# A change to a kernel

A Trainium2 kernel in Tile. Each change is traced through the code before it is run; then its result is given, and at the end why.

## The inputs

From the reference program:

~~~python
D_MODEL = 1024
BATCH = 1
SEQ = 1024
DEPTH = 1
DEC_BATCH = 1
DEC_SEQ = 32
PAST_LEN = 256
CHUNK = 64
GLA_HEADS = 4
GLA_DK = 64
GLA_DV = 128
GLA_LR = 16
GLA_GATE_TAU = 16.0
GDN_HEADS = 4
GDN_DK = 128
GDN_DV = 128
CONV_W = 4
GLA_QK = GLA_HEADS * GLA_DK
GLA_V = GLA_HEADS * GLA_DV
GDN_QK = GDN_HEADS * GDN_DK
GDN_V = GDN_HEADS * GDN_DV
GDN_QKV = 2 * GDN_QK + GDN_V
D_MIX = GLA_V + GDN_V
IN_SIZES = (GLA_QK, GLA_QK, GLA_V, GLA_LR, GLA_V, GDN_QKV, GDN_HEADS, GDN_HEADS, GDN_V)
N_IN = GLA_QK * 2 + GLA_V * 2 + GLA_LR + GDN_QKV + 2 * GDN_HEADS + GDN_V
PEER_HEADS = 8
PEER_QDIM = 256
PEER_HALF = PEER_QDIM // 2
N_KEYS = 128
N_EXPERTS = N_KEYS * N_KEYS
PEER_TOPK = 16
PEER_BLOCK = 256
NORM_EPS = 1e-6
kernel_name = "hymba_gla_gdn_peer_stream_step"
_drawn_inputs = setup_inputs
def setup_inputs(seed: int = 0) -> dict:
    key = jax.random.key(seed)
    ks = jax.random.split(key, 24)
    f32 = jnp.float32
    nrm = lambda k, shape, scale: jax.random.normal(k, shape, f32) * scale
    dt = jnp.exp(jax.random.uniform(ks[12], (DEPTH, GDN_HEADS), f32, math.log(1e-3), math.log(1e-1)))
    return {
        "x_prompt": nrm(ks[0], (BATCH, SEQ, D_MODEL), 1.0),
        "x_sample": nrm(ks[1], (DEC_BATCH, DEC_SEQ, D_MODEL), 1.0),
        "state_gla": nrm(ks[2], (DEPTH, DEC_BATCH, GLA_HEADS, GLA_DK, GLA_DV), 0.1),
        "state_gdn": nrm(ks[3], (DEPTH, DEC_BATCH, GDN_HEADS, GDN_DK, GDN_DV), 0.1),
        "state_gdn_conv": nrm(ks[4], (DEPTH, DEC_BATCH, CONV_W - 1, GDN_QKV), 1.0),
        "norm_mix_w": 1.0 + nrm(ks[5], (DEPTH, D_MODEL), 0.02),
        "w_in": nrm(ks[6], (DEPTH, D_MODEL, N_IN), D_MODEL ** -0.5),
        "gla_w_gk2": nrm(ks[7], (DEPTH, GLA_LR, GLA_QK), GLA_LR ** -0.5),
        "gla_b_gk": nrm(ks[8], (DEPTH, GLA_QK), 0.1),
        "gla_norm_w": 1.0 + nrm(ks[9], (DEPTH, GLA_DV), 0.02),
        "gdn_conv_w": nrm(ks[10], (DEPTH, CONV_W, GDN_QKV), CONV_W ** -0.5),
        "gdn_a_log": jnp.log(jax.random.uniform(ks[11], (DEPTH, GDN_HEADS), f32, 1.0, 16.0)),
        "gdn_dt_bias": jnp.log(jnp.expm1(dt)),
        "gdn_norm_w": 1.0 + nrm(ks[13], (DEPTH, GDN_DV), 0.02),
        "w_out": nrm(ks[14], (DEPTH, D_MIX, D_MODEL), D_MIX ** -0.5),
        "norm_ffn_w": 1.0 + nrm(ks[15], (DEPTH, D_MODEL), 0.02),
        "peer_wq": nrm(ks[16], (DEPTH, D_MODEL, PEER_HEADS * PEER_QDIM), D_MODEL ** -0.5),
        "peer_k1": nrm(ks[17], (DEPTH, PEER_HEADS, N_KEYS, PEER_HALF), PEER_HALF ** -0.5),
        "peer_k2": nrm(ks[18], (DEPTH, PEER_HEADS, N_KEYS, PEER_HALF), PEER_HALF ** -0.5),
        "peer_u": nrm(ks[19], (DEPTH, N_EXPERTS, D_MODEL), D_MODEL ** -0.5),
        "peer_v": nrm(ks[20], (DEPTH, N_EXPERTS, D_MODEL), D_MODEL ** -0.5),
        "norm_final_w": 1.0 + nrm(ks[21], (D_MODEL,), 0.02),
    }
def setup_inputs(seed=0):
    import zlib
    import numpy as np
    out = dict(_drawn_inputs(seed))
    spreads = {}
    factors = {'gla_norm_w': 6.87,
     'gdn_norm_w': 7.304,
     'norm_ffn_w': 8.0,
     'peer_wq': 4.343,
     'peer_k1': 4.385,
     'peer_k2': 4.439,
     'peer_u': 4.698,
     'peer_v': 4.214,
     'norm_final_w': 2.745}
    for name, (base, spread) in spreads.items():
        noise = np.random.default_rng([zlib.crc32(name.encode()), seed]).standard_normal(out[name].shape)
        drawn = base * np.exp(spread * noise) if base else spread * noise
        out[name] = __import__('jax').numpy.asarray(drawn.astype(out[name].dtype))
    for name, factor in factors.items():
        out[name] = (out[name] * factor).astype(out[name].dtype)
    return out
~~~

## The kernel

This version passes the check below. Parts that the changes do not touch are left out, as marked.

~~~python
from contextlib import ExitStack, nullcontext
from itertools import chain
import numpy as np
import concourse.bass as bass
import concourse.tile as tile
from concourse import mybir
from concourse._compat import with_exitstack
from concourse.masks import make_identity
F32 = mybir.dt.float32
F32R = mybir.dt.float32r
I32 = mybir.dt.int32
U8 = mybir.dt.uint8
U16 = mybir.dt.uint16
# ... lines 14 to 17 left out
P = 128
D = 1024
KB = D // P
SEQ = 1024
DEC = 32
NT = SEQ // P
EPS = 1e-6
NEG = -3.0e38
TOPK = 16
NCAND = 50
LENS = [16, 8, 5, 4, 3, 2, 2, 2]
OFFS = [0, 16, 24, 29, 33, 36, 38, 40, 42, 43, 44, 45, 46, 47, 48, 49]
PROJ = [[0, "S"], [1, 2, 3], [4, 5, 6], [7]]
GROUPS = [[0], [1, "S"], [2, 3], [4, 5], [6, 7]]
# ... lines 32 to 45 stand in the diff
WDB = 3
# ... lines 47 to 53 stand in the diff
    return ap.to_broadcast(shape)
@with_exitstack
def layer_kernel(ctx: ExitStack, tc: tile.TileContext, A: dict):
    nc = tc.nc
    mm = nc.tensor.matmul
    const = ctx.enter_context(tc.tile_pool(name="const", bufs=1))
    dram = ctx.enter_context(tc.tile_pool(name="dram", bufs=1, space=bass.MemoryType.DRAM))
    psum = ctx.enter_context(tc.tile_pool(name="psum", bufs=1, space=bass.MemoryType.PSUM))
    gs = ctx.enter_context(tc.tile_pool(name="gs", bufs=1, side="right"))
    rctx = ExitStack()
    rt = rctx.enter_context(tc.tile_pool(name="rt", bufs=1))
    mctx = ExitStack()
    mc = mctx.enter_context(tc.tile_pool(name="mc", bufs=1))
    mx = mctx.enter_context(tc.tile_pool(name="mx", bufs=1))
    nbank = [0]
    def bank(name, stream=None):
        if stream is None:
            nbank[0] += 1
            stream = ("rt", "gla", "rt", "gla", "gdA", "gdB")[nbank[0] % 6]
        return psum.tile([P, 512], F32, name=name, tag=stream, bufs=1 if stream in ("gdA", "gdB") else 2)
# ... lines 74 to 84 left out
    nc.gpsimd.affine_select(out=tri, in_=tri, pattern=[[1, P]], base=0, channel_multiplier=-1,
                            compare_op=ALU.is_ge, fill=0.0)
    stc = mc.tile([P, P], F32, name="stc")
    nc.gpsimd.memset(stc, 1.0)
    nc.gpsimd.affine_select(out=stc, in_=stc, pattern=[[-1, P]], base=-1, channel_multiplier=1,
                            compare_op=ALU.is_ge, fill=0.0)
# ... lines 91 to 97 left out
    nc.vector.tensor_scalar(noffs, offs, -1.0, 1.0, op0=ALU.mult, op1=ALU.add)
# ... lines 99 to 102 left out
    def ntok(t):
        return DEC if t == "S" else P
    xres, h2d, xdram = {}, {}, {}
    MD = sum(ntok(t) for t in DENSE)
    dcol = {t: i * P for i, t in enumerate(DENSE)}
    h2Td = dram.tile([P, KB, MD], F32, name="h2Td")
    where, d_sm, d_qk, d_cv, d_tm = {}, [], [], [], []
    for g, ts in enumerate(PROJ):
# ... lines 111 to 113 left out
        d_sm.append(dram.tile([64, n], F32, name=f"d_sm{g}"))
        d_qk.append(dram.tile([P, 4, n], F32, name=f"d_qk{g}"))
        d_cv.append(dram.tile([P, 12, n], F32, name=f"d_cv{g}"))
        d_tm.append(dram.tile([3, n, 512], F32, name=f"d_tm{g}"))
    gd = dram.tile([P, P // CB, MD // GT, CB * GT], F32, name="gd")
    def rms_scale(x, n, pool):
        ss = pool.tile([P, 1], F32, name="rs_ss", bufs=3)
        if pool.name == "rt":
            junk = rt.tile([P, D], BF16, name="rs_junk", tag="T")
        elif pool.name == "dv":
            junk = dn.tile([P, D], BF16, name="rs_junk", tag="w", bufs=3)
        else:
            junk = gp.tile([P, D], F32, name="rs_junk", tag="vg", bufs=VB)
# ... lines 127 to 153 left out
    for g, ts in enumerate(PROJ):
        aA.append(mc.tile([P, len(ts), 4], F32, name=f"aA{g}"))
        egA.append(mc.tile([P, len(ts), 12], F32, name=f"egA{g}"))
        nrA.append(mc.tile([P, len(ts), 20], F32, name=f"nrA{g}"))
    def pieces(g):
        ts = PROJ[g]
        nf = sum(t != "S" for t in ts)
# ... lines 161 to 176 left out
        e = p1.tile(S3, F32, name="ge")
# ... lines 178 to 209 left out
    def project(g):
        tiles = PROJ[g]
        ni = len(tiles)
        N = (ni - 1) * P + ntok(tiles[-1])
        first, last = g == 0, g == len(PROJ) - 1
        sample = tiles[-1] == "S"
# ... lines 216 to 221 left out
        for t in tiles:
            x = rt.tile([P, D], F32, name="x", tag="xr", bufs=2)
            nc.sync.dma_start(x[:ntok(t)], A["xs"] if t == "S" else A["xp"][t * P:(t + 1) * P, :])
            xin.append(x)
            if t == tiles[0]:
                nmix = rt.tile([P, D], F32, name="nmix", tag="wqb", bufs=WQ)
                nc.sync.dma_start(nmix, bass.AP(tensor=A["nmix"].tensor, offset=A["nmix"].offset, ap=[[0, P], [1, D]]))
        direct = N < 2 * P
        if direct:
            hx = rt.tile([P, KB, N], F32, name="hx", tag="h2T") if first else p1.tile([P, KB, N], F32, name="hx", tag="hh")
        else:
            hh = p1.tile([P, KB, 3 * P], F32R, name="hh")
            hl = p1.tile([P, KB, 3 * P], F32R, name="hl")
        loads = [0]
        def chunk(src):
            loads[0] += 1
            own = ("w", "wqb", "wh", "wl")[loads[0] % 4] if first else "w"
            if own == "wqb":
                w = rt.tile(list(src.shape), F32, name="w", tag="wqb", bufs=WQ)
            else:
                w = p1.tile(list(src.shape), F32, name="w", tag=own, bufs=WB)
# ... lines 243 to 245 left out
            wh = p1.tile(list(src.shape), F32R, name="wh", tag="wh", bufs=WB)
            wl = p1.tile(list(src.shape), F32R, name="wl", tag="wl", bufs=WB)
            return split(wh, wl, w)
        for i, t in enumerate(tiles):
            n, x = ntok(t), xin[i]
            ss = p1.tile([P, 1], F32, name="ss", bufs=2)
            junk = rt.tile([P, D], BF16, name="rs_junk", tag="T")
            nc.scalar.activation(junk[:n], x[:n], AF.Square, accum_out=ss[:n])
            nc.scalar.activation(ss[:n], ss[:n], AF.Ln, bias=eps[:n], scale=1.0 / D)
            nc.scalar.activation(ss[:n], ss[:n], AF.Exp, scale=-0.5)
            nc.vector.scalar_tensor_tensor(x[:n], x[:n], ss[:n], nmix[:n], op0=ALU.mult, op1=ALU.mult)
# ... lines 257 to 268 left out
        def by_channel(src):
            p = pbank("pcm")
            for kh in range(2):
                w = chunk(src[kh])
                if direct:
                    for k in range(4):
                        mm(p[:, :N], w[:, k], hx[:, kh * 4 + k], start=kh + k == 0, stop=kh * 4 + k == KB - 1)
                    continue
                for a, b in ((w[0], hh), (w[0], hl), (w[1], hh)):
# ... lines 278 to 286 stand in the diff
            pk["gw"] = p1.tile([P, 2, P], F32, name="gw")
            for i, nm in enumerate(("glanw", "gdnnw")):
                nc.sync.dma_start(pk["gw"][:, i, :],
                                    bass.AP(tensor=A[nm].tensor, offset=A[nm].offset, ap=[[0, P], [1, P]]))
            pk["hist"] = p1.tile([P, 12, 3], F32, name="hist")
            nc.vector.memset(pk["hist"], 0.0)
            pk["tails"] = p1.tile([P, 12, 3], F32, name="tails")
            nc.sync.dma_start(pk["tails"], A["sconv"])
            pk["dtb"] = row_bcast("dtb", A["dtb"], 4, p1)
            nexa = pk["nexa"] = row_bcast("nexa", A["alog"], 4, p1)
# ... lines 297 to 304 stand in the diff
        yield None
# ... lines 306 to 312 stand in the diff
                n, o = ntok(t), i * P + (3 if t == "S" else 0)
                mm(pn[:n, i:i + 1], sq[:, o:o + n], ones[:, 0:1], start=True, stop=True)
            for i0, i1, n in pieces(g):
                nc.scalar.copy(ss[:n, i0:i1, b], pn[:n, i0:i1])
# ... lines 317 to 325 stand in the diff
                continue
            b = u - 4
            nf = N - DEC if sample else N
            L = N + 3 if sample else N
            ci = p1.tile([P, 3 * P + 3], F32, name="ci", bufs=1)
            nc.vector.tensor_copy(ci[:, 0:3], hist[:, b, :])
            nc.scalar.copy(ci[:, 3:3 + nf], p[:, :nf])
            nc.vector.tensor_copy(hist[:, b, :], ci[:, nf:nf + 3])
            if sample:
# ... lines 335 to 361 stand in the diff
            acc = [pbank("ptm") for _ in range((ni + 1) // 2)]
            ps = [acc[i // 2][:, (i % 2) * 256:(i % 2) * 256 + 256] for i in range(ni)]
            for kh in range(4):
                w = chunk(A["win_t"][u, kh])
                if direct:
                    for i, t in enumerate(tiles):
                        n = ntok(t)
                        for k in range(2):
                            mm(ps[i][:n], hx[:, kh * 2 + k, i * P:i * P + n], w[:, k],
                               start=kh + k == 0 and i % 2 == 0, stop=kh * 2 + k == KB - 1, skip_group_check=True)
                    yield None
                    continue
                for ws, hs in ((w[0], (hh, hl)), (w[1], (hh,))):
                    for i, t in enumerate(tiles):
                        n = ntok(t)
                        for k in range(2):
                            for h in hs:
                                mm(ps[i][:n], h[:, kh * 2 + k, i * P:i * P + n], ws[:, k],
                                   start=kh == 0 and k == 0 and ws is w[0] and h is hh and i % 2 == 0,
                                   stop=ws is w[1] and kh * 2 + k == KB - 1, skip_group_check=True)
                yield None
            os = []
            for i, t in enumerate(tiles):
                n = ntok(t)
                o = p1.tile([P, 256], F32, name="o", bufs=OB)
                nc.scalar.activation(o[:n], ps[i][:n], AF.Silu if c else AF.Copy)
                os.append(o)
            if c:
                mixer_tables()
            for i, (t, o) in enumerate(zip(tiles, os)):
                n = ntok(t)
                if c:
                    o3 = o[:n].rearrange("p (h e) -> p h e", h=2)
                    nc.vector.tensor_tensor(o3, o3, bc(gw[:n, c - 1, None, :], [n, 2, P]), op=ALU.mult)
                nc.sync.dma_start(d_tm[g][c, i * P:i * P + n, hf * 256:(hf + 1) * 256], o[:n])
            yield None
        if sample:
            nc.sync.dma_start(A["o_conv_s"], tails)
        if last:
            nc.sync.dma_start(A["o_conv_p"], hist)
    def inputs(t):
        n = ntok(t)
        g, c0 = where[t][0], where[t][1] * P
        sml = mtile([64, n], "sml", bufs=2)
        nc.sync.dma_start(sml, d_sm[g][:, c0:c0 + n])
        nc.vector.memset(sml[32:33], 1.0)
        qk = mtile([P, 4, n], "qk", bufs=2)
        nc.sync.dma_start(qk, d_qk[g][:, :, c0:c0 + n])
        cv = mtile([P, 12, n], "cv", bufs=2)
        nc.sync.dma_start(cv, d_cv[g][:, :, c0:c0 + n])
        mixT[t] = rt.tile([P, KB, n], F32, name="mixT", tag="mixS" if t == "S" else "mixT", bufs=1 if t == "S" else 3)
        return gdn_free(t, cv), gla(t, qk, sml[:33])
    def by_token(t, c):
        n = ntok(t)
        g, c0 = where[t][0], where[t][1] * P
        x = mx.tile([P, 512], F32, name=f"tm{c}", tag="tm", bufs=TM)
        nc.sync.dma_start(x[:n], d_tm[g][c, c0:c0 + n, :])
        return x
    def mtile(shape, name, tag=None, bufs=1):
        return mx.tile(shape, F32, name=name, tag=tag or name, bufs=bufs)
    def out_proj(tiles):
        for t in tiles:
            xres[t] = rt.tile([P, D], F32, name="xr", bufs=2)
            nc.sync.dma_start(xres[t][:ntok(t)], A["xs"] if t == "S" else A["xp"][t * P:(t + 1) * P, :])
        for half in range(8):
            w = rt.tile([P, KB, P], F32, name="wch", tag="wqb", bufs=WQ)
            nc.sync.dma_start(w, A["wout"][half])
# ... lines 429 to 436 left out
        for t in tiles:
            n = ntok(t)
            xdram[t] = dram.tile([n, D], F32, name=f"xd_{t}")
            nc.sync.dma_start(xdram[t], xres[t][:n])
    def route(tiles):
        offs = {}
        N = 0
# ... lines 444 to 447 left out
        nffn = rt.tile([P, D], F32, name="nffn", tag="wqb", bufs=WQ)
        nc.sync.dma_start(nffn, bass.AP(tensor=A["nffn"].tensor, offset=A["nffn"].offset, ap=[[0, P], [1, D]]))
        for t in tiles:
            n = ntok(t)
            r = rms_scale(xres[t][:n], n, rt)
            h2 = xres[t]
            nc.vector.scalar_tensor_tensor(h2[:n], h2[:n], r[:n], nffn[:n], op0=ALU.mult, op1=ALU.mult)
            transpose_rows(h2T, offs[t], h2, n, stream="rt")
            if t in DENSE:
                nc.sync.dma_start(h2Td[:, :, dcol[t]:dcol[t] + n], h2T[:, :, offs[t]:offs[t] + n])
            else:
                h2d[t] = dram.tile([n, D], F32, name=f"h2d_{t}")
                nc.sync.dma_start(h2d[t], h2[:n])
        vt = {t: rt.tile([P, 16, 16], F32, name="vt", bufs=2) for t in tiles}
        it = {t: rt.tile([P, 16, 16], U16, name="it", bufs=2) for t in tiles}
        for b in range(16):
            w = rt.tile([P, KB + 1, P], F32, name="wqb", tag="wqb", bufs=WQ)
            nc.sync.dma_start(w, A["wq"][b])
# ... lines 466 to 469 left out
            nc.scalar.copy(qb, p[:, :N])
            ps = bank("psc", "rt")
            for i, t in enumerate(tiles):
                n = ntok(t)
                mm(ps[:n, i * P:(i + 1) * P], qb[:, offs[t]:offs[t] + n], w[:, KB, :], start=True, stop=True)
            for i, t in enumerate(tiles):
                n = ntok(t)
                sc = rt.tile([P, P], F32, name="sc", bufs=2)
                nc.scalar.copy(sc[:n], ps[:n, i * P:(i + 1) * P])
                sc2 = rt.tile([P, P], F32, name="sc2", bufs=2)
                nc.vector.max(vt[t][:n, b, 0:8], sc[:n])
                nc.vector.max_index(it[t][:n, b, 0:8], vt[t][:n, b, 0:8], sc[:n])
                nc.vector.match_replace(sc2[:n], vt[t][:n, b, 0:8], sc[:n], NEG)
                nc.vector.max(vt[t][:n, b, 8:16], sc2[:n])
                nc.vector.max_index(it[t][:n, b, 8:16], vt[t][:n, b, 8:16], sc2[:n])
            yield None
            if tiles == GROUPS[0] and (b + 1) % (16 // SP0) == 0:
                h = (b + 1) // 2
                yield from select(tiles[0], vt[tiles[0]], it[tiles[0]], h - 8 // SP0, h)
        if tiles != GROUPS[0]:
            chosen.extend((t, vt[t], it[t]) for t in tiles)
    def routing(tiles):
        yield from out_proj(tiles)
        yield from route(tiles)
    def gla(t, qk, glrT):
# ... lines 495 to 497 left out
        if t == "S":
            S = mtile([P, 2, P], "s1_S", tag="w1k", bufs=8)
            nc.sync.dma_start(S, A["sgla"].rearrange("(c two) d e -> (two d) c e", two=2))
        else:
            S = S1["P"]
# ... lines 503 to 507 left out
        nc.vector.scalar_tensor_tensor(la[:n], xg[:n], -1.0, xg[:n], op0=ALU.mult, op1=ALU.min)
# ... lines 509 to 519 left out
        nc.vector.tensor_tensor(qe, qk[:, 0:2], eG, op=ALU.mult)
# ... lines 521 to 527 left out
        nc.vector.tensor_tensor(kd[:n], kd[:n], pk[:n, :256], op=ALU.mult)
# ... lines 529 to 531 left out
        for lv in range(-1, n.bit_length() - 1):
            if lv < 0:
                qh, kh = qk[:, 0:2], qk[:, 2:4]
            else:
# ... lines 536 to 544 left out
                kh = mtile([P, 2, n], "kh", tag="w1k", bufs=8)
                for c in range(2):
                    nc.vector.tensor_tensor(out=qh[:, c].rearrange("p (b x) -> p b x", x=s),
                                            in0=qk[:, c].rearrange("p (b x) -> p b x", x=2 * s)[:, :, s:],
                                            in1=E4[:, c, :, s:], op=ALU.mult)
                nc.vector.tensor_tensor(kh, qk[:, 2:4], E, op=ALU.mult)
            pa = [bank("pga0", st), bank("pga1", st)]
            w = n if lv < 0 else n // 2
            for h in range(4):
                c, r = h // 2, (h % 2) * 64
                mm(pa[h % 2][:n, c * w:(c + 1) * w], kh[r:r + 64, c, :], qh[r:r + 64, c, :], start=True, stop=True)
# ... lines 556 to 566 left out
        for h in range(4):
            c, r = h // 2, (h % 2) * 64
            mm(oh[h], qe[r:r + 64, c, :], S[r:r + 64, c, :], start=True, stop=False)
# ... lines 570 to 578 left out
        for c in range(2):
            nc.vector.scalar_tensor_tensor(S[:, c, :], S[:, c, :], eG[:, c, n - 1:n], pS[:, c * P:(c + 1) * P],
                                           op0=ALU.mult, op1=ALU.add)
        if t == "S":
            nc.sync.dma_start(A["o_gla_s"].rearrange("(c two) d e -> (two d) c e", two=2), S)
        transpose_rows(mixT[t], 0, mix, n, halves=[0], stream=st)
    def head_norm(n, o, rq, gate, mix=None):
        which = "A" if rq is None else "B"
# ... lines 587 to 593 stand in the diff
            nc.vector.tensor_tensor(ss[:n], ss[:n], rq[:n, 4:8], op=ALU.mult)
        nc.scalar.activation(ss[:n], ss[:n], AF.Ln, bias=eps[:n], scale=1.0 / 128)
        nc.scalar.activation(ss[:n], ss[:n], AF.Exp, scale=-0.5)
        if rq is not None:
            nc.vector.tensor_tensor(ss[:n], ss[:n], rq[:n, 0:4], op=ALU.mult)
        for h in range(4):
            nc.vector.scalar_tensor_tensor(mix[:n, h * P:(h + 1) * P], o[h],
                                           ss[:n, h:h + 1], gate[:n, h * P:(h + 1) * P],
                                           op0=ALU.mult, op1=ALU.mult)
        return mix
    def gdn_free(t, cv):
# ... lines 605 to 616 left out
        nc.vector.tensor_tensor(out=dec[:n], in0=dec[:n], in1=bc(tri[:n, None, :n], [n, 4, n]), op=ALU.mult)
# ... lines 618 to 623 left out
        for h in range(4):
            nc.vector.scalar_tensor_tensor(LT[:n, h, :], pc[:n, h * n:(h + 1) * n], br2[:n, h:h + 1],
                                           dec[:n, h, :], op0=ALU.mult, op1=ALU.mult)
# ... lines 627 to 631 left out
        nc.vector.tensor_tensor(QK[:n], pq[:n, :4 * n].rearrange("p (h t) -> p h t", h=4), dec[:n], op=ALU.mult)
# ... lines 633 to 638 left out
        for lv in range(nlv):
            if lv == 0:
                ML = mtile([P, 4, n], "ML", tag="w2k", bufs=W2)
                nc.vector.tensor_tensor(ML[:n], LT[:n], bc(lm0[:n, None, :n], [n, 4, n]), op=ALU.mult)
# ... lines 643 to 650 left out
            p1 = bank("pi1", st)
# ... lines 652 to 674 left out
    def gdn_state(t):
        n = ntok(t)
        if t == "S":
            S = mx.tile([P, 4, P], F32, name="s2_S", tag="w2k", bufs=W2)
            nc.sync.dma_start(S, A["sgdn"].rearrange("h d e -> d h e"))
        else:
            S = S2["P"]
# ... lines 682 to 691 left out
        pv = bank("pdv", "gdB")
# ... lines 693 to 695 left out
        nc.vector.tensor_tensor(vy[:n], pv[:n].rearrange("p (h d) -> p h d", h=4),
                                bc(nr[:n, 8:12, None], [n, 4, P]), op=ALU.mult)
        yield None
        p = bank("pks", "gdB")
        for h in range(4):
            mm(p[:n, h * P:(h + 1) * P], cv[:, 4 + h, :], S[:, h, :], start=True, stop=True)
        ry = vy
        for h in range(4):
            nc.vector.scalar_tensor_tensor(ry[:n, h, :], p[:n, h * P:(h + 1) * P], eg[:n, h:h + 1], vy[:n, h, :],
                                           op0=ALU.mult, op1=ALU.subtract)
        yield None
        py = bank("py", "gdB")
        for h in range(4):
            mm(py[:n, h * P:(h + 1) * P], XT[:n, h, :], ry[:n, h, :], start=True, stop=True)
        z = mx.tile(H4, F32, name="z", tag="w2k", bufs=W2)
        nc.vector.tensor_tensor(z[:n], py[:n].rearrange("p (h d) -> p h d", h=4), bc(nbr2[:n, :, None], [n, 4, P]),
                                op=ALU.mult)
        zd = mx.tile(H4, F32, name="zd", tag="w2k", bufs=W2)
        nc.vector.tensor_tensor(out=zd[:n], in0=z[:n], in1=bc(eg[:n, 4:8, None], [n, 4, P]), op=ALU.mult)
        yield None
        p = bank("pqs", "gdB")
        for h in range(4):
            mm(p[:n, h * P:(h + 1) * P], cv[:, h, :], S[:, h, :], start=True, stop=True)
        o = mx.tile([P, 512], F32, name="od", tag="w2k", bufs=W2)
        o3 = o.rearrange("p (h d) -> p h d", h=4)
        nc.vector.tensor_tensor(o3[:n], p[:n].rearrange("p (h d) -> p h d", h=4), bc(eg[:n, 0:4, None], [n, 4, P]),
                                op=ALU.mult)
# ... lines 723 to 731 left out
        for h in range(4):
            nc.vector.scalar_tensor_tensor(S[:, h, :], S[:, h, :], eg[:, 8 + h:9 + h], p[:, h * P:(h + 1) * P],
                                           op0=ALU.mult, op1=ALU.add)
        yield None
        if t == "S":
            nc.sync.dma_start(A["o_gdn_s"].rearrange("h d e -> d h e"), S)
# ... lines 738 to 740 left out
    def select(t, vt, it, h0=0, h1=8):
        n, H = ntok(t), h1 - h0
# ... lines 743 to 745 left out
        ca = rt.tile([P, 8, NCAND], F32, name="ca")
        for q in range(8):
            ln, of = LENS[q], OFFS[q]
            nc.vector.tensor_tensor(ca[:n, :H, of:of + ln], bc(v4[:, :, 0, q:q + 1], [n, H, ln]),
                                    v4[:, :, 1, 0:ln], op=ALU.add)
        nc.vector.tensor_tensor(ca[:n, :H, 42:50], v4[:, :, 0, 8:16], bc(v4[:, :, 1, 0:1], [n, H, 8]), op=ALU.add)
        scv = rt.tile([P, 8, 16], F32, name="scv")
        pos = rt.tile([P, 8, 16], U16, name="pos")
        yield None
        for h in range(H):
            ca2 = rt.tile([P, NCAND], F32, name="ca2", bufs=2)
            nc.vector.max(scv[:n, h, 0:8], ca[:n, h, :])
            nc.vector.max_index(pos[:n, h, 0:8], scv[:n, h, 0:8], ca[:n, h, :])
            nc.vector.match_replace(ca2[:n], scv[:n, h, 0:8], ca[:n, h, :], NEG)
            nc.vector.max(scv[:n, h, 8:16], ca2[:n])
            nc.vector.max_index(pos[:n, h, 8:16], scv[:n, h, 8:16], ca2[:n])
            if h % 2:
                yield None
        sc = scv[:n, :H]
        posf = rt.tile([P, 8, 16], F32, name="posf")[:n, :H]
        nc.vector.tensor_copy(posf, pos[:n, :H])
        S3 = [n, H, 16]
        M = rt.tile([P, 15, P], U8, name="M")[:n, :, :H * 16]
        for q in range(15):
            nc.scalar.activation(M[:, q, :], posf.rearrange("p h k -> p (h k)"), AF.Relu, bias=noffs[:n, q:q + 1])
        M4 = M.rearrange("p q (h k) -> p q h k", h=H)
        yield None
        if h0 == 0:
            pool = rt if t in DENSE else gs
            picked[t] = [rt.tile([P, P], U16, name="i1", bufs=len(DENSE)), rt.tile([P, P], U16, name="i2", bufs=len(DENSE)),
# ... lines 776 to 778 left out
        base = rt.tile([P, 8, 16], F32, name="base")[:n, :H]
# ... lines 780 to 783 left out
                nc.vector.copy_predicated(base, M4[:, q - 1], bc(offs[:n, q - 1:q, None], S3))
            if q % 4 == 0:
                yield None
        nc.vector.tensor_tensor(base, posf, base, op=ALU.subtract)
        q2 = rt.tile([P, 8, 16], U16, name="q2")[:n, :H]
        nc.vector.scalar_tensor_tensor(q2, posf, float(OFFS[8]), base, op0=ALU.is_lt, op1=ALU.mult)
        T = rt.tile([P, 8, 16, 8], U16, name="T")[:n, :H]
        nc.scalar.copy(T, bc(i4[:, :, 1, None, 0:8], [n, H, 16, 8]))
        for w in (8, 4, 2, 1):
            bit = rt.tile([P, 8, 16], U16, name="bit", bufs=2)[:n, :H]
            nc.vector.tensor_scalar(bit, q2, w, None, op0=ALU.bitwise_and)
            nc.vector.copy_predicated(T[:, :, :, 0:w], bc(bit[:, :, :, None], [n, H, 16, w]),
                                      bc(i4[:, :, 1, None, 8:16], [n, H, 16, 8]) if w == 8 else T[:, :, :, w:2 * w])
        nc.scalar.copy(i2, T[:, :, :, 0])
        if t not in DENSE:
            row_numbers(t, hs)
        yield None
        nc.vector.tensor_tensor(g3, sc, bc(sc[:, :, 0:1], S3), op=ALU.subtract)
        nc.scalar.activation(g3, g3, AF.Exp)
        gsum = rt.tile([P, 8], F32, name="gsum")[:n, :H]
        nc.vector.tensor_reduce(out=gsum, in_=g3, axis=AX.X, op=ALU.add)
        nc.vector.reciprocal(gsum, gsum)
        nc.vector.tensor_tensor(g3, g3, bc(gsum[:, :, None], S3), op=ALU.mult)
        yield None
        if h1 == 8:
            sel[t] = picked[t] if t in DENSE else prepare_rows(t)
    def selecting(wait=False):
        while chosen or (wait and running[0]):
            if chosen:
                yield from select(*chosen.pop(0))
            else:
                yield None
# ... lines 816 to 818 left out
    def gate_matrix(t):
        i1, i2, gate = sel[t]
# ... lines 821 to 825 left out
        for i, x in enumerate((ff[:n, 0, :], ff[:n, 1, :], gate[:n])):
# ... lines 827 to 859 left out
    def dense(hp):
        M = MD
        vrows = A["v"].rearrange("(a b) d -> b a d", b=P)
        for j in range(P // CB):
# ... lines 864 to 866 left out
            ws, vs = [], []
            for b in range(CB):
# ... lines 869 to 889 left out
                vx = dv.tile([P, D], F32, name="vx", tag="vx", bufs=4)
                nc.sync.dma_start(vx, vrows[blk])
                vh = dv.tile([P, D], F32R, name="vh", bufs=CB)
                vl = dv.tile([P, D], F32R, name="vl", bufs=CB)
                vs.append(split(vh, vl, vx))
            if j == 0:
                acc = [dv.tile([P, D], F32, name=f"acc{t}") for t in DENSE]
                for t, a in zip(DENSE, acc):
                    nc.sync.dma_start(a, xdram[t])
            for ti in range(len(DENSE)):
                for half in range(2):
# ... lines 901 to 903 left out
                    for b in range(CB):
                        mm3(p, [x[:, ts_] for x in ws[b]], [x[:, cs] for x in vs[b]], b == 0, b == CB - 1)
                    nc.vector.tensor_tensor(acc[ti][:, cs], acc[ti][:, cs], p, op=ALU.add)
        nf = dv.tile([P, D], F32, name="nfD", tag="vx", bufs=4)
        load_nfin(nf)
        for t, a in zip(DENSE, acc):
            final_norm(a, dv, nf)
            nc.sync.dma_start(A["yp"][t * P:(t + 1) * P, :], a)
    def load_nfin(dst):
        nc.sync.dma_start(dst, bass.AP(tensor=A["nfin"].tensor, offset=A["nfin"].offset, ap=[[0, P], [1, D]]))
    def final_norm(x, pool, nf):
        r = rms_scale(x, P, pool)
        nc.vector.scalar_tensor_tensor(x, x, r, nf, op0=ALU.mult, op1=ALU.mult)
    def idx_of(ap):
        return bass.IndirectOffsetOnAxis(ap=ap, axis=0)
    def row_numbers(t, hs):
        if hs.start == 0:
            picked[t] += [rt.tile([P, P], F32, name="ef"), gs.tile([P, P], I32, name="ei", bufs=NG)]
        i1, i2, _, ef, ei = [x[:ntok(t), hs.start * 16:hs.stop * 16] for x in picked[t]]
        nc.vector.scalar_tensor_tensor(ef, i1, 128.0, i2, op0=ALU.mult, op1=ALU.add)
        nc.vector.tensor_copy(ei, ef)
    def prepare_rows(t):
        _, _, gate, ef, ei = picked[t]
        n = ntok(t)
        eiT = gs.tile([P, P], I32, name="eiT", bufs=NG)
# ... lines 929 to 931 left out
        if t == "S":
            ei, gate = spread(ei, "eiS", I32), spread(gate, "gateS", F32)
        return ei, eiT, gate
    def spread(x, name, dtype):
        y = gs.tile([P, DEC], dtype, name=name)
# ... lines 937 to 939 left out
    def u_phase(t, ei, eiT, gate):
        act = gs.tile([P, P], F32, name="act", bufs=2)
        h2 = ge.tile([P, D], F32, name="h2", bufs=1)
        slots = DEC if t == "S" else P
        if t == "S":
            for c in range(4):
                nc.sync.dma_start(h2[c * DEC:(c + 1) * DEC], h2d[t])
# ... lines 947 to 965 stand in the diff
                    cs = slice(c * DEC, (c + 1) * DEC)
                    mm(pw[cs, :DEC], act[:, :DEC], ident[:, cs], start=True, stop=True, tile_position=(0, c * DEC))
            else:
                nc.tensor.transpose(pw[:, :P], act, ident)
            nc.scalar.copy(wT[:, :ntok(t)], pw[:, :ntok(t)])
        ready[t] = eiT, wT
    def v_phase(t, more):
        eiT, wT = ready[t]
        pv = [bank("pv0", "pv"), bank("pv1", "pv")]
        ns = ntok(t) // 4
        W4 = wT[:, :ntok(t)].rearrange("p (c r) -> p c r", c=4)
        for r in range(ns):
            wd = gp.tile([P, 4, 32], F32, name="wd", bufs=WDB)
            nc.vector.scalar_tensor_tensor(wd, bc(iota128[:, None, :32], [P, 4, 32]), float(r),
                                           bc(W4[:, :, r:r + 1], [P, 4, 32]), op0=ALU.is_equal, op1=ALU.mult)
            vs = []
            for c in range(4):
                tok = c * ns + r
                own = (r * 4 + c) % (VB + UB + 1)
                if more and own >= VB:
                    g = (ge if own < VB + UB else gp).tile([P, D], F32, name="ug", bufs=UB if own < VB + UB else 1)
                else:
                    g = gp.tile([P, D], F32, name="vg", bufs=VB)
                nc.gpsimd.indirect_dma_start(out=g, out_offset=None, in_=A["v"],
                                             in_offset=idx_of(eiT[:, tok:tok + 1]))
                vs.append(g)
                yield None
            def product(half, c):
                return mm(pv[half][c * 32:(c + 1) * 32, :], wd[:, c, :], vs[c][:, half * 512:(half + 1) * 512],
# ... lines 995 to 999 left out
        x = gp.tile([P, D], F32, name="xf", tag="vg", bufs=VB)
        if t == "S":
# ... lines 1002 to 1009 left out
        nf = gp.tile([P, D], F32, name="nf", tag="vg", bufs=VB)
        load_nfin(nf)
        final_norm(x, gp, nf)
        if t == "S":
            for c in range(4):
                nc.sync.dma_start(A["ys"][c * ns:(c + 1) * ns], x[c * 32:c * 32 + ns])
        else:
            nc.sync.dma_start(A["yp"][t * P:(t + 1) * P, :], x)
    def urgent(gen):
        while True:
            with tc.high_priority():
                if next(gen, 0) == 0:
                    return
            yield None
    def some(gen, n, pace=1):
        while n is None or n > 0:
            for _ in range(pace):
                if next(gen, 0) == 0:
                    return
            n = n and n - 1
            yield None
    def values(t, more):
        return urgent(v_phase(t, more))
    def weave(*gens):
        gens = [g for g in gens if g is not None]
        while gens:
# ... lines 1036 to 1041 stand in the diff
    ge = ctx.enter_context(tc.tile_pool(name="ge", bufs=1, side="right", reuse_waits="tile"))
    weave(project(0))
    lmt = mc.tile([P, 7, P], BF16, name="lmt")
    lm0 = mc.tile([P, P], F32, name="lm0")
    lmw = mc.tile([P, P], F32, name="lmw", tag="eps2")
    lmu = mc.tile([P, 8, P], U8, name="lmu")
    nc.gpsimd.memset(lmt, 1.0)
    for i in range(7):
# ... lines 1050 to 1053 left out
        for dst, pats in ((lm, (([[-2 * s, nb], [0, 2], [0, s]], 0, 1),
# ... lines 1055 to 1060 left out
            for pat, base, cm in pats:
                nc.gpsimd.affine_select(out=v, in_=v, pattern=pat, base=base, channel_multiplier=cm,
                                        compare_op=ALU.is_ge, fill=0.0)
# ... lines 1064 to 1067 left out
    nc.sync.dma_start(gk2[:16], A["gk2"])
    nc.sync.dma_start(gk2[32:33], A["bgk"])
    S1, S2 = {}, {}
    S1["P"] = mc.tile([P, 2, P], F32, name="s1_P")
    S2["P"] = mc.tile([P, 4, P], F32, name="s2_P")
    nc.gpsimd.memset(S1["P"], 0.0)
    nc.gpsimd.memset(S2["P"], 0.0)
    sel, picked, mixT = {}, {}, {}
    gdn_pending = {}
    behind, chosen = iter(()), []
    projects = {g: project(g) for g in range(1, len(PROJ))}
    done = set()
    def finished(t):
        done.add(t)
# ... lines 1082 to 1112 stand in the diff
    gx = rctx.enter_context(tc.tile_pool(name="gx", bufs=1, reuse_waits="tile"))
    dn = ctx.enter_context(tc.tile_pool(name="dn", bufs=1, side="right", reuse_waits="tile"))
    running = [True]
    gms = chain(*(gate_matrix(t) for t in GORD[:GN]))
    weave(selecting(True), chain(behind, mark_end()), gms)
    weave(selecting(), chain(gms, *(gate_matrix(t) for t in GORD[GN:])))
    hp = dense_in()
# ... lines 1120 to 1128 stand in the diff
            gla_norm_w, gdn_conv_w, gdn_a_log, gdn_dt_bias, gdn_norm_w, w_out, norm_ffn_w, peer_wq, peer_k1,
            peer_k2, peer_u, peer_v, norm_final_w):
    w = np.asarray(w_in)[0]
    edges = np.cumsum([0, 256, 256, 512, 16, 512, 1536, 4, 4, 512])
    gq, gk, gv, glr, gg, dqkv, da, db, dz = [w[:, a:b] for a, b in zip(edges[:-1], edges[1:])]
    def rows(m):
        return m.reshape(KB, P, m.shape[1]).transpose(1, 0, 2)
    wc = np.concatenate([gq, gk, dqkv, gv, gg, dz], 1)
    wsm = np.zeros((D, P), w.dtype)
    wsm[:, 0:16], wsm[:, 36:40], wsm[:, 40:44] = glr, da, db
    def parts(m, k):
        return rows(m).reshape(P, KB // k, k, m.shape[1]).transpose(1, 0, 2, 3)
    win_c = np.stack([parts(wc[:, i:i + P], 4) for i in range(0, 2048, P)])
    win_t = np.stack([parts(wc[:, i:i + 256], 2) for i in range(2048, 3584, 256)])
# ... lines 1143 to 1146 left out
    return dict(
# ... lines 1148 to 1151 left out
        win_c=win_c, win_t=win_t, win_s=parts(wsm, 4),
# ... lines 1153 to 1155 left out
        wout=np.stack([rows(wo[:, i:i + P]) for i in range(0, D, P)]),
        wq=np.stack([np.concatenate([rows(wqm[:, b * P:(b + 1) * P]), k12[:, b:b + 1]], 1) for b in range(16)]),
        ut=np.asarray(peer_u)[0].reshape(P, P, KB, P).transpose(1, 3, 2, 0),
        u=np.asarray(peer_u)[0], v=np.asarray(peer_v)[0])
def kernel(**inputs):
    import concourse.bacc as bacc
    from concourse.bass_utils import run_bass_kernel_spmd
    nc = bacc.Bacc("TRN2", target_bir_lowering=False, num_devices=1)
    arrays, A = {}, {}
    for name, a in prepare(**inputs).items():
        a = np.ascontiguousarray(a)
        arrays[name] = a
        A[name] = nc.dram_tensor(name, a.shape, mybir.dt.from_np(a.dtype), kind="ExternalInput").ap()
    for name, shape in OUTS.items():
        A[name] = nc.dram_tensor(name, shape, F32, kind="ExternalOutput").ap()
    with tile.TileContext(nc, schedule_with_timeline_sim=True) as tc:
        layer_kernel(tc, A)
# ... lines 1173 to 1177 left out
~~~

## The check

Each version is built for the chip and then run in the instruction-level simulator with its race detector on. The run must end, and the outputs must be finite and agree with the reference within bounds. A version can fail by a data race, a semaphore race, a deadlock, NaN or inf, wrong values, a read of memory that it has not written, or a refusal by the build. The simulator fills memory that was never written with NaN and refuses most reads of bytes that still belong to an earlier tile. Tile gives a tile its slot at its first write; tiles of one tag take their slots in the order in which the code first writes them, while other ready work may be reordered; a deadlock over slots is found when the kernel is built.

## Change 1, to the kernel above

~~~diff
--- before.py
+++ after.py
@@ -32,14 +32,12 @@
 DENSE = [2, 3, 4, 5]
 CB = 4
 OB = 2
-ORDER = [0, "S", 1, 2, 3, 4, 5, 6, 7]
-COMING = {1: [1], 3: [2], 4: [3]}
-AT_ONCE = [0, 1]
-BGN = [0, 0, 0, 0, 14, 14, 14, 14, 14, 14]
+BGN = 14
 GORD = [2, 3, 4, 5]
 GN = 2
 WB = 2
 WQ = 3
+LAG = 2
 UB = 3
 VB = 5
 NG = NT + 1 - len(DENSE)
@@ -47,7 +45,7 @@
 EARLY = [0, "S", 1]
 SP0 = 2
 W2 = 10
-GATHERS = [([0, "S", 1], []), ([], [0]), ([6], ["S", 1]), ([7], [6]), ([], [7])]
+GATHERS = [([], [0]), ([6], ["S", 1]), ([7], [6]), ([], [7])]
 TM = 4
 GT = 32
 def bc(ap, shape):
@@ -278,9 +276,11 @@
                     for k in range(4):
                         mm(p[:, :N], a[:, k], b[:, kh * 4 + k, :N], start=b is hh and a is w[0] and kh + k == 0,
                            stop=a is w[1] and kh * 4 + k == KB - 1)
+                if kh == 0:
+                    yield None
             return p
         def row_tile():
-            return p1.tile([P, 3 * P], F32, name="row", bufs=3)
+            return p1.tile([P, 2, 3 * P], F32, name="row", bufs=2)
         if first:
             cw = pk["cw"] = p1.tile([P, 12, 4], F32, name="cw")
             nc.sync.dma_start(cw, A["convw"])
@@ -297,8 +297,8 @@
             nc.scalar.activation(nexa, nexa, AF.Exp)
             nc.vector.tensor_scalar(nexa, nexa, -1.0, None, op0=ALU.mult)
         cw, gw, hist, tails = pk["cw"], pk["gw"], pk["hist"], pk["tails"]
-        p = by_channel(A["win_s"])
-        row = row_tile()
+        p = yield from by_channel(A["win_s"])
+        row = row_tile()[:, 0]
         nc.scalar.copy(row[:64, :N], p[:64, :N])
         nc.sync.dma_start(d_sm[g], row[:64, :N])
         ib = frame_gates(g, p1, row, pk["dtb"], pk["nexa"])
@@ -306,7 +306,6 @@
         ss = p1.tile([P, ni, 8], F32, name="ssn")
         if sample:
             nc.vector.memset(ss, 1.0)
-        rows = []
         def norms(b, sq):
             pn = bank("pn", "rt")
             for i, t in enumerate(tiles):
@@ -317,9 +316,9 @@
             if b == 7:
                 frame_norms(g, p1, ss, ib)
         for u in range(16):
-            p = by_channel(A["win_c"][u])
+            p = yield from by_channel(A["win_c"][u])
             if u < 4:
-                row = row_tile()
+                row = row_tile()[:, 0]
                 nc.scalar.activation(row[:, :N], p[:, :N], AF.Copy, scale=0.125 if u < 2 else 1.0)
                 nc.sync.dma_start(d_qk[g][:, u, :], row[:, :N])
                 yield None
@@ -335,27 +334,26 @@
                 nc.vector.tensor_copy(ci[:, nf + 3:nf + 6], tails[:, b, :])
                 nc.scalar.copy(ci[:, nf + 6:L + 3], p[:, nf:N])
                 nc.vector.tensor_copy(tails[:, b, :], ci[:, L:L + 3])
-            row = row_tile()
+            if b % 2 == 0:
+                pair = row_tile()
+            row = pair[:, b % 2]
             nc.scalar.activation(row[:, :L], ci[:, 0:L], AF.Copy, scale=cw[:, b, 0:1])
             for i in range(1, 4):
                 nc.vector.scalar_tensor_tensor(row[:, :L], ci[:, i:i + L], cw[:, b, i:i + 1], row[:, :L],
                                                op0=ALU.mult, op1=ALU.add)
-            rows.append((b, row))
-            if len(rows) < 2:
-                yield None
+            yield None
+            if b % 2 == 0:
                 continue
-            for _, row in rows:
-                nc.scalar.activation(row[:, :L], row[:, :L], AF.Silu)
+            nc.scalar.activation(pair[:, :, :L], pair[:, :, :L], AF.Silu)
             mixer_tables()
-            for b, row in rows:
+            for j in range(2):
                 if b < 8:
                     sq = p1.tile([P, 3 * P], F32, name="sq", bufs=1)
-                    nc.scalar.activation(sq[:, :L], row[:, :L], AF.Square)
-                    norms(b, sq)
-                nc.sync.dma_start(d_cv[g][:, b, 0:nf], row[:, 0:nf])
-                if sample:
-                    nc.sync.dma_start(d_cv[g][:, b, nf:], row[:, nf + 3:L])
-            rows = []
+                    nc.scalar.activation(sq[:, :L], pair[:, j, :L], AF.Square)
+                    norms(b - 1 + j, sq)
+            nc.sync.dma_start(d_cv[g][:, b - 1:b + 1, 0:nf], pair[:, :, 0:nf])
+            if sample:
+                nc.sync.dma_start(d_cv[g][:, b - 1:b + 1, nf:], pair[:, :, nf + 3:L])
             yield None
         for u in range(6):
             c, hf = divmod(u, 2)
@@ -587,7 +585,7 @@
         if mix is None:
             mix = mx.tile([P, 512], F32, name="mix")
         ss = mx.tile([P, 4], F32, name="hn_ss" + which, bufs=1)
-        junk = mx.tile([P, P], F32, name="hn_junk" + which)
+        junk = mx.tile([P, P], BF16, name="hn_junk" + which)
         for h in range(4):
             nc.scalar.activation(junk[:n], o[h], AF.Square, accum_out=ss[:n, h:h + 1])
         if rq is not None:
@@ -947,19 +945,24 @@
         else:
             nc.sync.dma_start(h2, h2d[t])
         yield None
-        for k in range(slots):
-            e = t in EARLY or k % 4 < 3
-            g = (ge if e else gp).tile([P, D], F32, name="ug", bufs=UB if e else 1)
-            nc.gpsimd.indirect_dma_start(out=g, out_offset=None, in_=A["u"], in_offset=idx_of(ei[:, k:k + 1]))
-            nc.vector.scalar_tensor_tensor(g, g, 1.0, h2, op0=ALU.mult, op1=ALU.mult,
-                                           accum_out=act[:, k:k + 1])
+        rows = []
+        for k in range(slots + LAG):
+            if k >= LAG:
+                g = rows.pop(0)
+                nc.vector.scalar_tensor_tensor(g, g, 1.0, h2, op0=ALU.mult, op1=ALU.mult,
+                                               accum_out=act[:, k - LAG:k - LAG + 1])
+            if k < slots:
+                e = t in EARLY or k % 4 < 3
+                g = (ge if e else gp).tile([P, D], F32, name="ug", bufs=UB if e else 1)
+                nc.gpsimd.indirect_dma_start(out=g, out_offset=None, in_=A["u"], in_offset=idx_of(ei[:, k:k + 1]))
+                rows.append(g)
             yield None
         with tc.high_priority():
             nc.scalar.activation(act[:, :slots], act[:, :slots], AF.Gelu_apprx_tanh)
             if t in EARLY:
                 mixer_tables()
             nc.vector.tensor_tensor(act[:, :slots], act[:, :slots], gate[:, :slots], op=ALU.mult)
-            wT = gs.tile([P, P], F32, name="wT", bufs=3)
+            wT = gs.tile([P, P], F32, name="wT", bufs=2)
             pw = bank("pw", "pv")
             if t == "S":
                 for c in range(4):
@@ -1036,6 +1039,21 @@
             for g in list(gens):
                 if next(g, 0) == 0:
                     gens.remove(g)
+    def together(*gens):
+        gens = [g for g in gens if g is not None]
+        while gens:
+            for g in list(gens):
+                if next(g, 0) == 0:
+                    gens.remove(g)
+            yield None
+    def alongside(main, *fill):
+        due = [0.0] * len(fill)
+        for _ in main:
+            for i, (g, pace) in enumerate(fill):
+                due[i] += pace
+                while due[i] >= 1:
+                    due[i] -= 1
+                    next(g, None)
     ready = {}
     p1ctx = ExitStack()
     p1 = p1ctx.enter_context(tc.tile_pool(name="p1", bufs=1))
@@ -1082,31 +1100,45 @@
         return [g for g in GROUPS if t in g and done.issuperset(g)]
     def frames_of(g):
         weave(some(projects[g], len(PROJ[g])))
+    def early_rows():
+        for t in EARLY:
+            while t not in sel:
+                yield None
+            yield from u_phase(t, *sel[t])
+    rows_u = early_rows()
+    def route_now(g):
+        return chain(routing(g), selecting())
     frames_of(1)
-    last = None
-    for k in range(len(ORDER) + 1):
-        cur = ORDER[k] if k < len(ORDER) else None
-        parts = [selecting(), some(behind, BGN[k]), chain(*(projects[g] for g in COMING.get(k, [])))]
-        if last is not None:
-            parts.append(gdn_state(last))
+    alongside(together(*inputs(0)), (projects[1], 0.8))
+    short = chain(together(*inputs("S")), gdn_state("S"))
+    alongside(chain(gdn_state(0), route_now(GROUPS[0])), (projects[1], 0.7), (short, 0.2))
+    finished(0)
+    alongside(together(projects[1], short), (rows_u, 1))
+    finished("S")
+    frames_of(2)
+    alongside(together(*inputs(1)), (projects[2], 1), (rows_u, 1.5))
+    nxt = inputs(2)
+    alongside(chain(gdn_state(1), route_now(GROUPS[1])), (projects[2], 0.7), (together(*nxt), 0.4), (rows_u, 1))
+    finished(1)
+    last = 2
+    left = together(*nxt)
+    for k in range(3, NT + 1):
+        cur = k if k < NT else None
+        parts = [selecting(), some(behind, BGN)]
+        if k == 3:
+            alongside(together(left, projects[2]), (rows_u, 1))
+            frames_of(3)
+            parts.append(projects[3])
+        parts.append(gdn_state(last))
         if cur is not None:
             parts += inputs(cur)
-        weave(*parts)
-        if k in COMING and COMING[k][-1] + 1 in projects:
-            frames_of(COMING[k][-1] + 1)
-        ready_now = finished(last) if last is not None else []
-        last = cur
-        if cur in AT_ONCE:
-            weave(gdn_state(cur))
-            last = None
-            for g in finished(cur):
-                weave(routing(g))
-                weave(selecting())
-        if k == max(COMING):
+        alongside(together(*parts), (rows_u, 1.5))
+        if k == 3:
             p1ctx.close()
             gp = ctx.enter_context(tc.tile_pool(name="gp", bufs=1, side="right", reuse_waits="tile"))
-        for g in ready_now:
+        for g in finished(last):
             behind = chain(behind, routing(g))
+        last = cur
     nc.sync.dma_start(A["o_gla_p"].rearrange("(c two) d e -> (two d) c e", two=2), S1["P"])
     nc.sync.dma_start(A["o_gdn_p"].rearrange("h d e -> d h e"), S2["P"])
     mctx.close()
@@ -1120,9 +1152,9 @@
     rctx.close()
     dv = ctx.enter_context(tc.tile_pool(name="dv", bufs=1, reuse_waits="tile"))
     dense(hp)
+    weave(rows_u)
     for us, vs in GATHERS:
-        us = [urgent(u_phase(t, *sel[t])) if t in EARLY else u_phase(t, *sel[t]) for t in us]
-        weave(chain(*(values(t, not us) for t in vs)), chain(*us))
+        weave(chain(*(values(t, not us) for t in vs)), chain(*(u_phase(t, *sel[t]) for t in us)))
 OUTS = dict(yp=(SEQ, D), ys=(DEC, D), o_gla_p=(4, 64, 128), o_gdn_p=(4, 128, 128), o_conv_p=(128, 12, 3),
             o_gla_s=(4, 64, 128), o_gdn_s=(4, 128, 128), o_conv_s=(128, 12, 3))
 def prepare(x_prompt, x_sample, state_gla, state_gdn, state_gdn_conv, norm_mix_w, w_in, gla_w_gk2, gla_b_gk,
~~~

### Trace

1. The diff, hunk by hunk.
   - Constants: `ORDER`, `COMING`, `AT_ONCE` go, `BGN` becomes 14, `LAG = 2` is new. `GATHERS` loses its first entry `([0, "S", 1], [])`.
   - `by_channel` yields after `kh == 0`; its PSUM tile `p` stays open across that yield.
   - `row_tile` goes from three `[P, 384]` slots to two `[P, 2, 384]` slots in `p1`.
   - `win_s` and `u < 4` use `row_tile()[:, 0]`. Convolution blocks write the halves of `pair`, and one Silu and one store serve two blocks.
   - `hn_junk` becomes BF16.
   - `u_phase`: each gather is issued `LAG` trips before its reduction. Tag `ug` is unchanged; `wT` goes from `bufs=3` to `bufs=2`.
   - `together` and `alongside` are new interleavers.
   - The main schedule is rewritten. `rows_u` runs the u phases of 0, S, 1 beside the mixer.
   - The tail drains `rows_u` with `weave(rows_u)`, then walks `GATHERS`.

2. `by_channel`. `p = yield from by_channel(...)` receives the generator's return value. The direct path takes `continue` before the yield, so no yield occurs there. The accumulation starts at `kh + k == 0` and stops at `kh * 4 + k == KB - 1`, into one bank. Does another matmul clear its bits between the halves? The bank belongs to the live tile `p`, and other banks get other tiles, so the sum survives the yield.

3. `row_tile` by hand. `u = 4`: `b = 0`, a new `pair`, `row = pair[:, 0]`, filled to `L`, yield, continue. `u = 5`: `b = 1`, `row = pair[:, 1]`, then Silu over `pair[:, :, :L]`. Both halves are written to `L` before that read. `norms(b - 1 + j, sq)` gives 0 and 1; the last squared pair is `b = 7`, giving 6 and 7, so `frame_norms` still fires once. The store `d_cv[g][:, 0:2, 0:nf]` takes `pair[:, :, 0:nf]`, shape `[P, 2, nf]` on both sides. For the sample, `nf + 3:L` has `N + 3 - nf - 3 = 32` columns, matching `nf:`. Last trip `b = 11` stores 10:12 of 12. Are two slots enough? The earlier pair is released by its store, which nothing later blocks.

4. Space. Row slots grow from 3 x 1536 = 4608 to 2 x 2 x 1536 = 6144 bytes, +1536; `hn_junk` shrinks by 256 per name and `wT` by 512. Growth is small and the total is not formable from the printed lines.

5. The u lag. At `k = 0` and `k = 1` gathers go out. At `k = 2` the row of 0 is popped and reduced into `act[:, 0:1]`, then gather 2 goes out: at most two rows wait, three slots (`UB`) serve EARLY tiles. Middle `k = 64`: reduces column 62. Last `k = 129` with `slots = 128`: reduces 127, no gather. For late tiles, `k % 4 == 3` uses the single `gp` slot; rows 3 and 7 share it, and row 3 is reduced at `k = 5`, before gather 7. Every `act` column below `slots` gets a write.

6. Order of the new schedule. Project 0 covers 0 and S. `projects[1]` (tiles 1, 2, 3) is drained by `together(projects[1], short)` before `inputs(1)` and `inputs(2)`. `projects[2]` (4, 5, 6) is drained at `k == 3`, before `inputs(4)`. `projects[3]` is in `parts` at `k == 3`, before `p1ctx.close()` and before `inputs(7)`. `left` is also drained before `gdn_state(2)`. So each DRAM block has its writer issued before its reader. `early_rows` waits on `sel` by yielding; `sel[0]` comes from `route_now(GROUPS[0])`, `sel` of 1 and S from group 1. `finished(2)` at k = 3 returns nothing; group [2, 3] is queued at k = 4. No loss there.

7. `wT`. The question is how many `wT` tiles are live at once. `ready[t] = eiT, wT` keeps each until `v_phase(t)`, which reads `W4` for every `r` in `range(ns)`. `values(...)` is created only in the `GATHERS` loop, after `weave(rows_u)`. `rows_u` runs `u_phase` for 0, S and 1 in order. So the code writes `wT(0)`, `wT(S)`, `wT(1)` before the first read by any `v_phase`. Three tiles are live on a tag of two slots. The third write, `nc.scalar.copy(wT..., pw...)` for tile 1, must take the slot of `wT(0)`, released only after `v_phase(0)`'s last `wd` multiply at r = 31.

8. Can `v_phase(0)` simply be scheduled ahead of that copy? Tile may reorder other ready work, so the late slot alone would be no cycle. Its needs: `wT(0)` and `eiT(0)` exist (`NG = 8 + 1 - 4 = 5` slots), `wd` has three slots, `vg` five. It also needs `pv = [bank("pv0", "pv"), bank("pv1", "pv")]`. `bank` gives tag `pv` two buffers, since only `gdA` and `gdB` get one.

9. Of the tiles of tag `pv`, these five are first written in this order: `pw(0)`, `pw(S)`, `pw(1)`, then `pv0` and `pv1` of tile 0. `pw(0)` takes a slot and is freed by the copy into `wT(0)`. `pw(S)` takes a slot too and is freed by the copy into `wT(S)`. `pw(1)`, the transpose of `act(1)`, takes a free one, say slot 0. Its only release is the copy into `wT(1)`, which waits for a `wT` slot. Then one of `pv0`/`pv1` gets slot 1 and the other must wait for slot 0.

10. Could the other bank's work free `wT(0)` alone? Each `wd` is read by products with `half` and `c`, `pv[half][c * 32:...]`, and `v_phase` holds three `wd` slots (`WDB = 3`). Without the second PSUM bank the products of that half never issue, so `wd` for r = 0, 1, 2 stay held and `wd` for r = 3 cannot be written. The exact lines 995 to 999 are left out, but both `pv` halves have to be written for the 1024 output columns. `wT(0)` is therefore read at most through r = 2 of 32 and never released.

11. The cycle closes: copy into `wT(1)` waits for `wT(0)`'s release; that waits for `wd` r = 3 to 31; those wait for products into the second `pv` bank; that bank waits for `pw(1)`'s release; that waits for the copy into `wT(1)`. Does `wT(S)`'s slot help? It is read by `v_phase("S")`, which stands after `v_phase(0)` and takes later `pv` tiles of the same tag, so no. Could tile 1's `pw` be written after `pv0`, `pv1`? Tiles of one tag are first written in code order, and `weave(rows_u)` puts `pw(1)` ahead. `tc.high_priority()` changes priority, not slots.

12. Remaining places. `act` with two slots: `act(1)` takes `act(0)`'s, whose last reader is its own `pw` transpose, already past. BF16 `junk` takes a ScalarE SBUF write whose sum goes to F32 `ss`; legal. The interleavers only call `next`, and a finished generator returns the default.

13. Weighing. The changes to rows, lag and schedule close. The `wT` count does not: three live tiles on two slots, coupled to a two-bank PSUM tag, form a cycle that holds on every schedule. The build is expected to find it as a slot deadlock before any value is computed; space in `p1` is the only lesser doubt.

Verdict before the run: it deadlocks (chance of passing: 4 in 100).

### Result

The version deadlocked.

~~~text
DeadlockException: Deadlock detected!
Tile wd_26165 (needed by I-26166, InstTensorScalarPtr from kernel.py::982) is waiting for a slot of tag 'wd' (without tag= or offset=, a tile's tag is its name) of pool 'gp' (bufs=3); all of that tag's slots are held by wd_26087, wd_26113, wd_26139.
Tile ug_26197 (needed by I-26200, InstDMACopy from kernel.py::992) is waiting for a slot of tag 'ug' (without tag= or offset=, a tile's tag is its name) of pool 'gp' (bufs=1); all of that tag's slots are held by ug_26141.
Tile vg_26145 (needed by I-26148, InstDMACopy from kernel.py::992) is waiting for a slot of tag 'vg' (without tag= or offset=, a tile's tag is its name) of pool 'gp' (bufs=5); all of that tag's slots are held by vg_26089, vg_26093, vg_26097, vg_26101, vg_26115.
Tile ug_26175 (needed by I-26178, InstDMACopy from kernel.py::992) is waiting for a slot of tag 'ug' (without tag= or offset=, a tile's tag is its name) of pool 'ge' (bufs=3); all of that tag's slots are held by ug_26119, ug_26123, ug_26127.
Tile wT_13084 (needed by I-13087, InstTensorCopy from kernel.py::973) is waiting for a slot of tag 'wT' (without tag= or offset=, a tile's tag is its name) of pool 'gs' (bufs=2); all of that tag's slots are held by wT_8633, wT_9241.
Tile pv1_26086 (needed by I-26109, InstMatmult from kernel.py::997) is waiting for a slot of tag 'pv' of pool 'psum' (bufs=2); all of that tag's slots are held by pv0_26085, pw_13085.
Tile h2_28670 (needed by I-28671, InstDMACopy from kernel.py::946) is waiting for a slot of tag 'h2' (without tag= or offset=, a tile's tag is its name) of pool 'ge' (bufs=1); all of that tag's slots are held by h2_26942.
If the tiles on a line above must be live at the same time, raise bufs= for their tag or give some of them another tag.
  line 1203, in kernel: with tile.TileContext(nc, schedule_with_timeline_sim=True) as tc:
~~~

## Trying a fix

Step 7 found this fault and steps 9 to 11 its cycle. The message matches: wT_13084, for the copy at line 973, waits on two slots held by wT_8633 and wT_9241, while pv1_26086 waits on pv0_26085 and pw_13085. The wd, vg and ug lines follow from that. The tag needs three slots.

~~~diff
--- before.py
+++ after.py
@@ -963,5 +963,5 @@
                 mixer_tables()
             nc.vector.tensor_tensor(act[:, :slots], act[:, :slots], gate[:, :slots], op=ALU.mult)
-            wT = gs.tile([P, P], F32, name="wT", bufs=2)
+            wT = gs.tile([P, P], F32, name="wT", bufs=3)
             pw = bank("pw", "pv")
             if t == "S":
~~~

With three slots the copies for 0, S and 1 need no release, so pw_13085 is freed and both pv banks open. In GATHERS, wT of 6 takes the slot of 0, whose v phase stands before it, and wT of 7 that of S, read beside the u phase of 6. The risk is space: 512 bytes per partition return to gs, on top of larger row slots, and the total cannot be formed. Another fault may have been hidden, since the build stopped here. Chance of passing: 77 in 100.

The patched version was refused by the build.

~~~text
ValueError: Not enough space for pool "ge" with 16 kb per partition, max_allocated=0 in MemoryType.SB. There was 15.5 kb per partition left
  Pool allocated at kernel.py:1060
  line 1204, in kernel: layer_kernel(tc, A)
~~~

### A second try, on top of the first

The first try's cause holds, but its patch fell short on space: this message comes before slots are scheduled. Pool "ge" needs 16 kb, three `ug` slots and one `h2` of 4096 bytes each, and 15.5 kb is left. The version with two `wT` slots passed this point, so the missing 0.5 kb is the third slot, 128 x 4 = 512 bytes in "gs". Change 1 spent that room on the 1536 bytes of `row_tile`. This repair supplies three `wT` slots at the total that "gs" had in change 1. `act` has the same shape and two slots. `rows_u` and each `chain` in `GATHERS` run the u phases one after another, so the `pw` product, the last reader of one `act`, stands before the next `act`'s first write. One slot serves, and the paired rows stay.

~~~diff
--- before.py
+++ after.py
@@ -937,5 +937,5 @@
         return y
     def u_phase(t, ei, eiT, gate):
-        act = gs.tile([P, P], F32, name="act", bufs=2)
+        act = gs.tile([P, P], F32, name="act", bufs=1)
         h2 = ge.tile([P, D], F32, name="h2", bufs=1)
         slots = DEC if t == "S" else P
~~~

"gs" returns to the size with which change 1 was built as far as the deadlock, so every pool should fit. One `act` slot makes the next reduction wait for the previous `pw`, which stands earlier in the code and waits only for earlier releases, so no cycle closes. The first message listed no wait among projection or mixer banks. What remains is a race or a wrong value in the new schedule, which no run has reached yet. Chance of passing: 85 in 100.

The patched version passed the check.

The pass confirms that three `wT` slots end the deadlock and that one `act` slot brings "gs" back to a size that fits; it ran in the simulator, not on a chip. The patch cures the fault. It takes back only the `wT` line of change 1, and the `act` line pays for it. Given up is the overlap of one tile's gating and `pw` with the next tile's first reductions.

## Why change 1 failed

The rule that decides the case comes from Tile: a tile waits while all slots of its tag are held, and tiles of one tag are first written in code order. The old kernel also wrote the `wT` of `0, "S", 1` before any `v_phase`, through the entry `([0, "S", 1], [])`; `bufs=3` protected it.

The first try's run showed a second limit. A pool takes its slot counts times its tile sizes out of the room that the other open pools leave. The old kernel had room for three `wT` and two `act` slots beside the smaller rows. With the pair rows, that room is 512 bytes short, and cutting `wT` only traded the refusal for a deadlock.

On a chip. The build stops while the instructions are being ordered, so no program exists and nothing reaches a chip.

The trace in hindsight. Step 7 decided it by counting three live `wT` tiles on two slots. Steps 8 to 11 showed why running `v_phase(0)` early does not help.

The recount agrees: `ns` = 32, `NG` = 5, row slots 4608 to 6144 bytes. The `wd` ids lie 26 apart and `wd_26087` follows `pv1_26086` directly, so the three held are r = 0, 1, 2.

Step 10 rested on left-out lines for the products. The message settles it, since matmul `I-26109` needs `pv1_26086`. Step 9's "say slot 0" was a free choice that changes nothing.

The space doubt of steps 4 and 13 did not stop this build, but it stopped the first repair by 0.5 kb.

To carry over. When a change cuts a tag's `bufs`, count how many of its tiles the code writes before the first reader runs. Then follow what the blocked write was meant to free, here a `pv` bank that the reader itself needs. Before restoring a slot, find the bytes for it: here `act` could give up exactly one slot of the same size.
